# A change to a kernel

A Trainium2 kernel in raw Bass. Each change is traced through the code before it is run; then its result is given, and at the end why.

## The inputs

From the reference program:

~~~python
D_MODEL = 1024
BATCH = 1
SEQ = 1024
DEPTH = 1
PLE_DIM = 256
GRID_W = 64
H_DIFF = 4
DH_DIFF = 64
DV_DIFF = 2 * DH_DIFF
H_NA = 8
DH_NA = 64
WIN_R = 8
WIN_C = 16
N_BUCKETS = 32
MAX_DIST = 128
Q_BLOCK = 128
W_A = H_DIFF * DV_DIFF
W_B = H_NA * DH_NA
D_MIX = W_A + W_B
SPLITS = (
    2 * H_DIFF * DH_DIFF,
    2 * H_DIFF * DH_DIFF,
    W_A,
    W_A,
    W_B,
    W_B,
    W_B,
    W_B,
)
D_IN = sum(SPLITS)
EPS = 1e-6
NEG = -1e30
_first_inputs = first_inputs
_narrow_inputs = first_inputs
DEPTH_2 = 2
SSM_GROUP = 16
N_GROUPS = D_MODEL // SSM_GROUP
SSM_STATE = 64
DT_MIN = 1e-3
DT_MAX = 1e-1
N_HEADS = 8
QK_NOPE = 128
QK_ROPE = 64
V_HEAD = 128
Q_LORA = 384
KV_LORA = 256
ROPE_THETA = 10000.0
SM_SCALE = (QK_NOPE + QK_ROPE) ** -0.5
NEG_INF = -1e30
D_FF = 4 * D_MODEL
N_A_LAYERS = DEPTH_2 // 2
N_B_LAYERS = DEPTH_2 - N_A_LAYERS
DN_ALPHA = (2 * DEPTH_2) ** 0.25
DN_BETA = (8 * DEPTH_2) ** -0.25
LN_EPS = 1e-5
RMS_EPS = 1e-6
_drawn_inputs = setup_inputs
def setup_inputs(seed=0):
    out = dict(first_inputs(seed))
    for name, value in second_inputs(seed + 1).items():
        if name != "x":
            out[name + "_2"] = value
    return out
def setup_inputs(seed=0):
    import zlib
    import numpy as np
    out = dict(_drawn_inputs(seed))
    spreads = {}
    factors = {'ssm_lam_re_2': 8.0,
     'ssm_lam_im_2': 2.829,
     'ssm_log_dt_2': 2.872,
     'ssm_b_re_2': 3.937,
     'ssm_b_im_2': 3.941,
     'ssm_c_re_2': 4.003,
     'ssm_c_im_2': 3.935,
     'kv_norm_g_2': 8.0,
     'q_norm_g_2': 8.0}
    for name, (base, spread) in spreads.items():
        noise = np.random.default_rng([zlib.crc32(name.encode()), seed]).standard_normal(out[name].shape)
        drawn = base * np.exp(spread * noise) if base else spread * noise
        out[name] = __import__('jax').numpy.asarray(drawn.astype(out[name].dtype))
    for name, factor in factors.items():
        out[name] = (out[name] * factor).astype(out[name].dtype)
    return out
~~~

## The kernel

This version passes the check below. Parts that the changes do not touch are left out, as marked.

~~~python
from contextlib import ExitStack
import numpy as np
import concourse.bass as bass
from concourse import mybir
F32 = mybir.dt.float32
F32R = mybir.dt.float32r
I32 = mybir.dt.int32
ALU = mybir.AluOpType
ACT = mybir.ActivationFunctionType
AX_X = mybir.AxisListType.X
P = 128
SEQ = 1024
D = 1024
NT = SEQ // P
KT = D // P
HALF = 512
# ... lines 17 to 21 left out
H_DIFF, DH = 4, 64
# ... lines 23 to 26 left out
N_GROUPS, GCH, NST = 64, 16, 64
# ... lines 28 to 30 left out
N_HEADS, NOPE, ROPE, VH = 8, 128, 64, 128
Q_LORA, KV_LORA = 384, 256
SM_SCALE = float((NOPE + ROPE) ** -0.5)
D_FF = 4096
FB = 256
# ... lines 36 to 46 left out
        self.hi, self.lo = hi, lo
    def at(self, *idx):
        return Pair(self.hi[idx], self.lo[idx])
def f32(ap):
    return ap.bitcast(F32)
def mm3(nc, out, a, b, start, stop):
    nc.tensor.matmul(out, a.hi, b.hi, start=start, stop=False)
    nc.tensor.matmul(out, a.hi, b.lo, start=False, stop=False)
    return nc.tensor.matmul(out, a.lo, b.hi, start=False, stop=stop)
# ... lines 56 to 58 left out
        self.ps = ctx.enter_context(nc.psum_tensor("banks", [P, 8, HALF], F32))
# ... lines 60 to 70 left out
def sems(nc, ctx, prefix, names):
    made = [nc.alloc_semaphore(name=f"{prefix}_{n}") for n in names.split()]
    USED.extend(made)
    return made
# ... lines 75 to 116 left out
class RowNorm:
    def __init__(self, nc, chip, tag, gain, shift, x, dst=None, banks=(4, 5, 6, 7)):
        self.nc, self.chip, self.x, self.dst, self.banks = nc, chip, x, dst, banks
        self.params = gain, shift
        self.gtile = chip.at("gain", 196, [P, D])
        self.btile = chip.at("shift", 200, [P, D])
# ... lines 123 to 125 left out
        (self.landed, self.half, self.aggr, self.var, self.cen, self.root, self.scaled, self.done, self.turned,
         self.hi, self.lo, self.again, self.stored) = sems(
            nc, None, tag, "landed half aggr var cen root scaled done turned hi lo again stored")
    def load(self, sp):
        for dst, src in zip((self.gtile, self.btile), self.params):
            sp.dma_start(dst[:, :], row_bcast(src)).then_inc(self.landed, 16)
    def centre(self, dve, j, src=None):
        v, x = self.nc.vector, self.x
        src = x[:, j, :] if src is None else src
        if j == 0:
            dve.wait_ge(self.landed, 32)
# ... lines 137 to 144 left out
        v.scalar_tensor_tensor(x[:, j, :], src, self.mv[:, j, 0:1], self.gtile[:, :],
                               ALU.subtract, ALU.mult).then_inc(self.cen, 1)
    def take_root(self, pool, j):
        pool.wait_ge(self.var, j + 1)
        self.nc.gpsimd.tensor_tensor(self.rstd[:, j:j + 1], self.rstd[:, j:j + 1], self.chip.neghalf[:, :],
                                     ALU.pow).then_inc(self.root, 1)
    def shift(self, pool, j):
        pool.wait_ge(self.scaled, j + 1)
        self.nc.gpsimd.tensor_tensor(self.x[:, j, :], self.x[:, j, :], self.btile[:, :], ALU.add).then_inc(self.done, 1)
    def finish(self, dve, j):
        dve.wait_ge(self.root, j + 1)
# ... lines 156 to 158 left out
    def root_and_shift(self, pool, j):
        self.take_root(pool, j)
        self.shift(pool, j)
    def scale(self, act, j):
        act.wait_ge(self.root, j + 1)
        act.wait_ge(self.cen, j + 1)
        self.nc.scalar.activation(self.x[:, j, :], self.x[:, j, :], ACT.Copy,
                                  scale=self.rstd[:, j:j + 1]).then_inc(self.scaled, 1)
# ... lines 167 to 170 left out
    def turn(self, pe, j):
        pe.wait_ge(self.done, j + 1)
        if j >= 2:
            pe.wait_ge(self.lo, 2 * j - 2)
        for q in range(2):
            for k in range(4):
                last = self.nc.tensor.transpose(self.bank(j, q)[:, k * P:(k + 1) * P],
                                                self.x[:, j, (4 * q + k) * P:(4 * q + k + 1) * P], self.chip.ident[:, :])
            last.then_inc(self.turned, 1)
    def high_parts(self, act, j):
        for q in range(2):
            act.wait_ge(self.turned, 2 * j + q + 1)
            self.nc.scalar.activation(self.view(self.dst.hi, j, q), self.bank(j, q).rearrange("p (k c) -> p k c", k=4),
                                      ACT.Copy).then_inc(self.hi, 1)
    def rescale(self, act, j):
        act.wait_ge(self.turned, 2 * j + 2)
        self.nc.scalar.mul(self.x[:, j, :], self.x[:, j, :], ALPHA).then_inc(self.again, 1)
    def low_parts(self, dve, j):
        for q in range(2):
            dve.wait_ge(self.hi, 2 * j + q + 1)
            self.nc.vector.tensor_tensor(self.view(self.dst.lo, j, q), self.bank(j, q).rearrange("p (k c) -> p k c", k=4),
                                         f32(self.view(self.dst.hi, j, q)), ALU.subtract).then_inc(self.lo, 1)
def token_rows(t, h, j):
    return t[:, bass.ds(h, 1), :].rearrange("p a (r c) -> p (a c) r", r=NT)[:, j * (P // NT):(j + 1) * (P // NT), :]
class Stream:
    def __init__(self, nc, chip, ctx, tag, kb, kt, cols, sources, per=1):
        self.nc, self.kt, self.cols, self.sources, self.per = nc, kt, cols, sources, per
        size = 4 * kt * cols / KB
        raw, *bufs = kb if isinstance(kb, tuple) else (kb, kb + size, kb + 3 * size)
        self.raw = chip.at(tag + "_raw", raw, [P, kt, cols])
        self.bufs = [chip.pair(f"{tag}_buf{b}", at, [P, kt, cols]) for b, at in enumerate(bufs)]
        self.landed, self.hi, self.split, self.held = sems(nc, ctx, tag, "landed hi split held")
        self.begun = False
    def load(self, eng, n, first=False):
        if not first:
            eng.wait_ge(self.split, n)
        for dst, src in self.sources(self.raw, n):
            eng.dma_start(dst, src).then_inc(self.landed, 16)
# ... lines 209 to 213 left out
    def first_hi(self, act):
        act.wait_ge(self.landed, 16 * self.per)
        self.nc.scalar.activation(self.bufs[0].hi[:, :, :], self.raw[:, :, :], ACT.Copy).then_inc(self.hi, 1)
    def first_lo(self, dve):
        dve.wait_ge(self.hi, 1)
        self.nc.vector.tensor_tensor(self.bufs[0].lo[:, :, :], self.raw[:, :, :], f32(self.bufs[0].hi[:, :, :]),
                                     ALU.subtract).then_inc(self.split, 1)
    def do_split(self, pool, n, b, done=None):
        nc, buf = self.nc, self.bufs[b]
        pool.wait_ge(self.landed, (n + 1) * (16 * self.per))
        if done:
            pool.wait_ge(done[0], done[1])
# ... lines 226 to 233 stand in the diff
            with pool.Fori(0, chunks // 2 - 1) as i:
                for b in range(2):
                    self.do_split(pool, i * 2 + (2 + b), b, (done, i * (2 * units) + (1 + b) * units))
class InPlaceStream:
    def __init__(self, nc, chip, tag, kbs, kt, cols, sources, per):
        self.nc, self.sources, self.per = nc, sources, per
        size = 4 * kt * cols / KB
        self.bufs = [chip.pair(f"{tag}_buf{b}", kb, [P, kt, cols]) for b, kb in enumerate(kbs)]
        self.raws = [chip.at(f"{tag}_raw{b}", kb + size, [P, kt, cols]) for b, kb in enumerate(kbs)]
        self.landed, self.hi, self.split = sems(nc, None, tag, "landed hi split")
        self.begun = False
    def load(self, eng, n, first=False):
        if not first:
            eng.wait_ge(self.landed, 16 * self.per * n)
        for dst, src in self.sources(self.raws[n % 2], n):
            eng.dma_start(dst, src).then_inc(self.landed, 16)
    def first_hi(self, act):
        act.wait_ge(self.landed, 16 * self.per)
        self.nc.scalar.activation(self.bufs[0].hi[:, :, :], self.raws[0][:, :, :], ACT.Copy).then_inc(self.hi, 1)
    def first_lo(self, dve):
        dve.wait_ge(self.hi, 1)
        self.nc.vector.tensor_tensor(self.bufs[0].lo[:, :, :], self.raws[0][:, :, :], f32(self.bufs[0].hi[:, :, :]),
                                     ALU.subtract).then_inc(self.split, 1)
    def do_split(self, pool, n):
        nc, buf, raw = self.nc, self.bufs[n % 2], self.raws[n % 2]
        pool.wait_ge(self.landed, (n + 1) * (16 * self.per))
        nc.gpsimd.tensor_copy(buf.hi[:, :, :], raw[:, :, :]).then_inc(self.hi, 1)
        pool.wait_ge(self.hi, n + 1)
        nc.gpsimd.tensor_tensor(buf.lo[:, :, :], raw[:, :, :], f32(buf.hi[:, :, :]), ALU.subtract).then_inc(self.split, 1)
class Mixers:
    def __init__(self, nc, chip, io):
        self.nc, self.chip, self.io = nc, chip, io
# ... lines 266 to 269 left out
        self.raw = at("winraw", 96, [P, KT, CH])
# ... lines 271 to 316 left out
def stage_mixers(nc, chip, io, ws, x1, x_rows):
# ... lines 318 to 327 left out
    with ExitStack() as ctx:
        s_xin = sems(nc, ctx, "mxx", " ".join(str(j) for j in range(NT)))
        s_win = sems(nc, ctx, "mxw", "0 1 2 3")
        s_sst = sems(nc, ctx, "mxst", "0 1 2 3")
        (s_load, s_const, s_ident, s_pad, s_rpb, s_wide, s_bst, s_gl, s_gs, s_xg, s_v, s_e, s_cm, s_bv, s_sed, s_lam) = sems(
            nc, ctx, "mxc", "load const ident pad rpb wide bst gl gs xg v e cm bv sed lam")
        (s_xs, s_xe, s_xp, s_xn, s_xt, s_xh, s_xl) = sems(nc, ctx, "mxn", "xs xe xp xn xt xh xl")
        (s_whi, s_split, s_p, s_pe, s_sq, s_red, s_rp, s_qn, s_qt, s_qh, s_ql) = sems(
# ... lines 336 to 434 left out
        def _(pool):
            def split(piece):
# ... lines 437 to 456 left out
            def root(g):
                d, rs = dense_before(g), m.rs[:, g % 2, :]
                pool.wait_ge(s_var, 2 * d + 2)
                nc.gpsimd.tensor_tensor(rs[:, 0:1], rs[:, 0:1], chip.neghalf[:, :], ALU.pow).then_inc(s_root, 1)
                pool.wait_ge(s_root, 3 * d + 1)
                nc.gpsimd.tensor_tensor(rs[:, 0:1], rs[:, 0:1], rs[:, 1:2], ALU.mult).then_inc(s_root, 1)
                pool.wait_ge(s_root, 3 * d + 2)
                nc.gpsimd.tensor_tensor(rs[:, 0:1], rs[:, 0:1], m.r[:, g % 2, 0:1], ALU.mult).then_inc(s_root, 1)
# ... lines 465 to 699 left out
        def _(act):
# ... lines 701 to 712 left out
            def taken(n):
# ... lines 714 to 726 left out
                nc.scalar.activation(m.sq[:, a % 2, :, 0:DH], src.rearrange("p (h d) -> p h d", d=DH), ACT.Square,
                                     scale=DH ** -0.5).then_inc(s_sq, 1)
# ... lines 729 to 755 left out
            def squares(g):
                if kind_of(g) == "D":
                    act.wait_ge(s_o, g + 1)
                    nc.scalar.activation(m.at[:, g % 2, 0:P], chip.ps[:, 7, 0:P], ACT.Square, scale=m.r[:, g % 2, 0:1],
                                         accum_out=m.ss[:, g % 2, :]).then_inc(s_ss, 1)
# ... lines 761 to 1037 left out
        self.nc, self.chip, self.ws, self.rows, self.x, self.x_scale, self.norm = nc, chip, ws, rows, x, x_scale, norm
# ... lines 1039 to 1053 left out
        ps, norm = self.chip.ps, self.norm
# ... lines 1055 to 1121 left out
        self.landed, = sems(chip.nc, None, "t5", "landed")
# ... lines 1123 to 1134 left out
def stage_mixer_product(nc, chip, io, ws, yt, x, xt, pt, t, then):
# ... lines 1136 to 1139 left out
    with ExitStack() as ctx:
        s_mm, s_ev, s_tr, s_v, s_e, s_ap, s_bb, s_cc, s_p, s_pn, s_ph, s_pl, s_t, s_hi, s_lo = sems(
# ... lines 1142 to 1178 left out
        def _(pe):
# ... lines 1180 to 1195 left out
            def turn(j):
                if j >= 2:
                    pe.wait_ge(s_lo, 2 * j - 2)
                pe.wait_ge(s_ev, narrow + j + 1)
                for h in range(2):
                    for k in range(4):
                        last = nc.tensor.transpose(bank(j, h)[:, k * P:(k + 1) * P],
                                                   x[:, j, (4 * h + k) * P:(4 * h + k + 1) * P], chip.ident[:, :])
                    last.then_inc(s_t, 1)
# ... lines 1205 to 1278 left out
        def _(dve):
            tiles, lows, embedded, ticks = [0], [0], [0], [0]
# ... lines 1281 to 1289 left out
            def low_parts():
                j = lows[0]
                lows[0] += 1
                for h in range(2):
                    dve.wait_ge(s_hi, 2 * j + h + 1)
                    nc.vector.tensor_tensor(columns(xt.lo, j, h), bank(j, h).rearrange("p (k c) -> p k c", k=4),
                                            f32(columns(xt.hi, j, h)), ALU.subtract).then_inc(s_lo, 1)
# ... lines 1297 to 1302 left out
            def turn():
                if tiles[0] > narrow + lows[0] + 1 or (tiles[0] == narrow + NT and lows[0] < NT):
                    low_parts()
                elif embedded[0] < 4 and tiles[0] == (12, 13, 15, 16)[embedded[0]]:
                    embedding_low()
                elif tiles[0] < narrow + NT:
                    add()
# ... lines 1310 to 1468 left out
def stage_s5(nc, chip, io, t, x, y):
    NB, PB, GB = 8, 4, 8
    n1 = CL + 1
    with ExitStack() as ctx:
# ... lines 1473 to 1486 left out
        kt = chip.at("kt", 138.5, [GCH, GB, P])
# ... lines 1488 to 1620 left out
        def _(act):
# ... lines 1622 to 1641 left out
            def in_columns(b):
                if b >= 2:
                    act.wait_ge(s_kt, b - 1)
                for c in range(2):
                    nc.scalar.activation(bbs[b % 2][c][:, :, :], pairs(t.bb[c], b), ACT.Copy,
                                         scale=(1.0, -1.0)[c]).then_inc(s_bb, 1)
# ... lines 1648 to 1683 left out
        def _(dve):
            def turned(b):
                dve.wait_ge(s_s, b + 1)
                r0, r1 = (pairs(z, b) for z in t.rot)
                S = [chip.ps[:, 6 + c, :].rearrange("p (a n) -> p a n", a=PB) for c in range(2)]
                w = [z[:, :, :] for z in tmp]
                nc.vector.tensor_tensor(w[0], S[0], r0, ALU.mult).then_inc(s_sr, 1)
                nc.vector.tensor_tensor(w[1], S[1], r1, ALU.mult).then_inc(s_sr, 1)
                dve.wait_ge(s_sr, 6 * b + 2)
                nc.vector.tensor_tensor(g[0][:, :, :], w[0], w[1], ALU.subtract).then_inc(s_sr, 1)
                dve.wait_ge(s_sr, 6 * b + 3)
                nc.vector.tensor_tensor(w[0], S[1], r0, ALU.mult).then_inc(s_sr, 1)
                nc.vector.tensor_tensor(w[1], S[0], r1, ALU.mult).then_inc(s_sr, 1)
                dve.wait_ge(s_sr, 6 * b + 5)
                nc.vector.tensor_tensor(g[1][:, :, :], w[0], w[1], ALU.add).then_inc(s_sr, 1)
# ... lines 1699 to 1748 left out
def stage_glu(nc, chip, io, ws, yt, gt, then):
    with ExitStack() as ctx:
# ... lines 1751 to 1755 left out
        def _(sp):
            ws.load_all(sp, KT)
            sp.wait_ge(ws.split, KT)
# ... lines 1759 to 1764 left out
        def _(pe):
            pe.sem_inc(s_pr, 4)
            with pe.Fori(0, KT // 2) as i:
                for b in range(2):
                    pe.wait_ge(ws.split, i * 2 + (b + 1))
# ... lines 1770 to 1779 left out
        def _(act):
            act.sem_inc(s_lo, 2)
            with act.Fori(0, KT // 2) as i:
                for u in range(4):
# ... lines 1784 to 1788 left out
                    nc.scalar.activation(hi.rearrange("p a n -> p (a n)"), pr[:, u % 2, :], ACT.Copy).then_inc(s_hi, 1)
        @block.vector
        def _(dve):
            with dve.Fori(0, KT // 2) as i:
                for u in range(4):
# ... lines 1794 to 1799 left out
                    nc.vector.tensor_tensor(lo, pr[:, u % 2, :], f32(hi), ALU.subtract).then_inc(s_lo, 1)
def stage_mlp(nc, chip, tag, product, w1, w2, xt, x, at1, at2, norm, store=None, latent=None, heads=None):
# ... lines 1802 to 1804 left out
    NB = D_FF // FB
    M = FB // P
    with ExitStack() as ctx:
# ... lines 1808 to 1811 left out
        s_m1, s_relu, s_sq, s_ahi, s_alo, s_m2, s_acc = sems(nc, ctx, tag, "m1 relu sq ahi alo m2 acc")
# ... lines 1813 to 1815 left out
        U1, U2 = 2 * M, 2 * NT
        @block.sync
        def _(sp):
# ... lines 1819 to 1822 left out
            sp.wait_ge(product.ws.split, product.CHUNKS)
# ... lines 1824 to 1830 left out
            if latent is not None:
                sp.wait_ge(s_m1, U1 * (NB - 1))
                latent.load(sp, 0)
                sp.wait_ge(ws2.split, NB)
                sp.wait_ge(s_m2, U2 * NB)
                latent.load(sp, 1)
                sp.wait_ge(s_m2, U2 * (NB + 1))
                heads.load(sp, 0)
            if store is not None:
# ... lines 1840 to 1844 left out
        def _(pool):
            product.pool(pool)
            ws1.do_split(pool, 0, 0)
            for j in range(NT):
                first.root_and_shift(pool, j)
            ws2.do_split(pool, 0, 0, (product.mm, product.narrow + NT))
            ws1.do_split(pool, 1, 1)
            ws2.do_split(pool, 1, 1)
            with pool.Fori(0, NB // 2 - 1) as i:
                for b in range(2):
                    ws1.do_split(pool, i * 2 + (2 + b), b, (s_m1, i * (2 * U1) + (1 + b) * U1))
                    ws2.do_split(pool, i * 2 + (2 + b), b, (s_m2, i * (2 * U2) + (2 + b) * U2))
            if latent is None:
                for j in range(NT - 1):
                    norm.root_and_shift(pool, j)
# ... lines 1860 to 1869 stand in the diff
                    latent.root(pool, j, m)
                if j + 3 < NT:
                    norm.shift(pool, j + 3)
                if j == 4:
                    heads.do_split(pool, 0)
        @block.tensor
        def _(pe):
# ... lines 1877 to 1879 left out
            pe.sem_inc(s_m2, U2)
            def hidden_unit(n, b, u):
                h, m = u // M, u % M
                pe.wait_ge(s_sq, n * U1 + (u + 1))
                for k in range(KT):
                    last = mm3(nc, chip.ps[:, u, :], ws1.bufs[b].at(slice(None), k, slice(m * P, m * P + P)),
                               xt.at(slice(None), k, slice(h * HALF, h * HALF + HALF)), k == 0, k == KT - 1)
                last.then_inc(s_m1, 1)
            def hidden_half(n, b, h):
                if h == 0:
                    pe.wait_ge(ws1.split, n + 1)
                for m in range(M):
                    hidden_unit(n, b, h * M + m)
            def output_unit(n, b, w, bank, begun=False):
                t, c = w // 2, w % 2
                for m in range(M):
                    last = mm3(nc, chip.ps[:, bank, :], a.at(slice(None), m, slice(t * P, t * P + P)),
                               ws2.bufs[b].at(slice(None), m, slice(c * HALF, c * HALF + HALF)),
                               m == 0 and not begun, m == M - 1)
# ... lines 1899 to 1903 left out
            def output_half(n, b, h, at):
                if h == 0:
                    pe.wait_ge(ws2.split, n + 1)
                pe.wait_ge(s_alo, n * U1 + (M * (h + 1) + 2))
# ... lines 1908 to 1910 left out
            def outputs_of(j):
                for c in range(2):
                    pe.wait_ge(s_acc, U2 * (NB - 1) + 2 * j + c + 3)
                    output_unit(NB - 1, 1, 2 * j + c, 6 + c)
            pe.wait_ge(ws1.split, 1)
            pe.wait_ge(product.added, product.narrow + NT - 2)
            pe.wait_ge(first.lo, NT)
            hidden_unit(0, 0, 0)
            first.turn(pe, NT - 2)
            hidden_unit(0, 0, 1)
            first.turn(pe, NT - 1)
            pe.wait_ge(product.added, product.narrow + NT)
            pe.wait_ge(first.lo, 2 * NT)
            hidden_unit(0, 0, 2)
            hidden_unit(0, 0, 3)
            with pe.Fori(0, NB // 2 - 1) as i:
                for b in range(2):
                    for h in range(2):
                        output_half(i * 2 + b, b, h, (i * 2 + b) * U2 + h * NT)
                        hidden_half(i * 2 + (b + 1), 1 - b, h)
            output_half(NB - 2, 0, 0, U2 * (NB - 2))
            hidden_half(NB - 1, 1, 0)
            output_half(NB - 2, 0, 1, U2 * (NB - 2) + NT)
            output_half(NB - 1, 1, 0, U2 * (NB - 1))
            if latent is None:
                hidden_half(NB - 1, 1, 1)
                pe.wait_ge(s_acc, U2 * (NB - 1) + NT + 4)
                for t in (4, 5):
                    rows_so_far(t, 2 * t - 4)
                pe.wait_ge(s_alo, U1 * NB + 2)
                for w in range(NT, U2):
                    output_unit(NB - 1, 1, w, 4 + w % 8 if w < 12 else w - 12, w < 12)
                return
            hidden_unit(NB - 1, 1, M)
# ... lines 1945 to 1955 stand in the diff
            latent.project(pe, 4)
            norm.turn(pe, 6)
            latent.project(pe, 5)
            pe.wait_ge(s_acc, U2 * NB + 4)
            latent.turn(pe, 0)
            latent.turn(pe, 1)
            norm.turn(pe, 7)
            latent.project(pe, 6)
            latent.turn(pe, 2)
            latent.turn(pe, 3)
            latent.project(pe, 7)
            pe.wait_ge(norm.lo, 2 * NT)
            for j in range(4, NT):
                latent.turn(pe, j)
        def hidden(t, u):
            h, m = u // M, u % M
            return t[:, m, h * HALF:(h + 1) * HALF]
        @block.scalar
        def _(act):
            if latent is not None:
# ... lines 1976 to 1978 left out
            def hidden_unit(n, u, freed):
                act.wait_ge(s_m1, n * U1 + (u + 1))
                act.wait_ge(s_alo, n * U1 + (u + 1))
                nc.scalar.activation(r[:, u % 2, :], chip.ps[:, u, :], ACT.Relu).then_inc(s_relu, 1)
                act.wait_ge(s_sq, n * U1 + (u + 5))
                act.wait_ge(s_m2, freed)
                nc.scalar.activation(hidden(a.hi, u), r[:, u % 2, :], ACT.Copy).then_inc(s_ahi, 1)
            with act.Fori(0, NB - 1) as n:
                for u in range(U1):
# ... lines 1988 to 1995 stand in the diff
                hidden_unit(NB - 1, M + 1, U2 * NB)
                for j in range(3, NT - 1):
                    norm.scale(act, j)
                return
            def turned(j):
# ... lines 2001 to 2010 stand in the diff
                latent.scale(act, j, 0)
                latent.squares(act, j, 1)
                latent.scale(act, j, 1)
                if j == 5:
                    latent.high(act, 0)
                    latent.high(act, 1)
                if j + 2 < NT:
                    turned(j + 2)
# ... lines 2019 to 2024 left out
        def _(dve):
            if latent is not None:
# ... lines 2027 to 2030 left out
            def hidden_unit(n, u):
                dve.wait_ge(s_relu, n * U1 + (u + 1))
                nc.vector.tensor_tensor(r[:, u % 2, :], r[:, u % 2, :], chip.ps[:, u, :], ALU.mult).then_inc(s_sq, 1)
                dve.wait_ge(s_ahi, n * U1 + (u + 1))
                nc.vector.tensor_tensor(hidden(a.lo, u), r[:, u % 2, :], f32(hidden(a.hi, u)),
                                        ALU.subtract).then_inc(s_alo, 1)
            def hidden_half(n, h):
                for m in range(M):
                    hidden_unit(n, h * M + m)
            def add(t, c, bank, at):
                dve.wait_ge(s_m2, at + (U2 + 1))
# ... lines 2042 to 2057 left out
            add_half(0, U2 * (NB - 2), {})
            hidden_half(NB - 1, 0)
            dve.wait_ge(s_acc, U2 * (NB - 2) + NT + 4)
            add_half(1, U2 * (NB - 2) + NT, {})
            add_half(0, U2 * (NB - 1), {1: 0, 3: 1})
            if latent is None:
                hidden_unit(NB - 1, M)
                norm.centre(dve, 2)
                hidden_unit(NB - 1, M + 1)
                norm.centre(dve, 3)
                for j in (4, 5):
                    dve.wait_ge(s_m2, U2 * NB + 2 * j + 2)
                    norm.centre(dve, j, chip.ps[:, 2 * j - 4:2 * j - 2, :].rearrange("p a n -> p (a n)"))
                for j in (6, 7):
                    for c in range(2):
                        add(j, c, 2 * (j - 6) + c, U2 * (NB - 1) + 2 * j + c)
                    dve.wait_ge(s_acc, U2 * (NB - 1) + NT + 4 + 2 * (j - 5))
# ... lines 2075 to 2077 left out
            def summed(j):
                for c in range(2):
                    add(j, c, 6 + c, U2 * (NB - 1) + 2 * j + c)
                dve.wait_ge(s_acc, U2 * (NB - 1) + 2 * j + 6)
                norm.centre(dve, j)
            norm.centre(dve, 2)
            hidden_unit(NB - 1, M)
# ... lines 2085 to 2097 stand in the diff
                if j + 2 < NT:
                    norm.low_parts(dve, j + 2)
                if j == 6:
                    latent.low(dve, 2)
                    latent.low(dve, 3)
            for j in range(4, NT):
                latent.low(dve, j)
class Latents:
    WIDTH = (KV_LORA, Q_LORA)
    BANK = (6, 7, 6, 7, 4, 5, 6, 7)
    def __init__(self, nc, chip, io, rows):
        at = chip.at
        self.nc, self.chip, self.io, self.rows = nc, chip, io, rows
        self.w = [chip.pair("kvp", 96, [P, KT, KV_LORA + ROPE]), chip.pair("qp", 136, [P, KT, Q_LORA])]
        self.raw = [at("kvraw", 106, [P, KT, KV_LORA + ROPE]), at("qraw", 148, [P, KT, Q_LORA])]
# ... lines 2113 to 2115 left out
        self.kropet = chip.pair("kropet", 196, [P, 1, SEQ])
        self.ang, self.red, self.rq = (at(f"ang{n}", 120 + n, [P, NT, ROPE // 2]) for n in range(3))
        self.post, self.posf = at("pos", 123, [P, NT], I32), at("posf", 123.25, [P, NT])
        self.freq = at("freq", 123.5, [P, ROPE // 2])
        self.cos, self.sin = at("cos", 204, [P, NT, ROPE // 2]), at("sin", 205, [P, NT, ROPE // 2])
        self.var = at("latvar", 206.75, [P, NT, 2])
# ... lines 2122 to 2129 stand in the diff
        name = ("kv_w_a_2", "q_w_a_2")[m]
        sp.dma_start(self.raw[m][:, :, :], self.io[name].rearrange("(k p) n -> p k n", p=P)).then_inc(self.landed[m], 16)
    def load_small(self, sp):
        io = self.io
        sp.dma_start(self.post[:, :], io["positions_2"].rearrange("(p j) -> p j", j=NT)).then_inc(self.landed[2], 16)
        sp.dma_start(self.freq[:, :], row_bcast(io["c_freq"])).then_inc(self.landed[2], 16)
        sp.dma_start(self.gains[:, 0:2], io["kv_norm_g_2"].rearrange("(k p) -> p k", p=P),
                     allow_slow_non_contiguous=True).then_inc(self.landed[2], 16)
        sp.dma_start(self.gains[:, 2:5], io["q_norm_g_2"].rearrange("(k p) -> p k", p=P),
# ... lines 2139 to 2146 stand in the diff
    def angles(self, dve):
        v, ticks = self.nc.vector, [0]
        def link(ins):
            ticks[0] += 1
            ins.then_inc(self.angled, 1)
            dve.wait_ge(self.angled, ticks[0])
        ang, red, rq = (z[:, :, :] for z in (self.ang, self.red, self.rq))
        half = [P, NT, ROPE // 2]
        dve.wait_ge(self.landed[2], 64)
# ... lines 2156 to 2164 left out
    def waves(self, act):
        act.wait_ge(self.angled, 8)
        self.nc.scalar.activation(self.sin[:, :, :], self.red[:, :, :], ACT.Sin).then_inc(self.waved, 1)
        self.nc.scalar.activation(self.cos[:, :, :], self.red[:, :, :], ACT.Sin, scale=0.5).then_inc(self.waved, 1)
    def cosines(self, dve):
        v, cos = self.nc.vector, self.cos[:, :, :]
        dve.wait_ge(self.waved, 2)
        v.tensor_tensor(cos, cos, cos, ALU.mult).then_inc(self.angled, 1)
        dve.wait_ge(self.angled, 9)
        v.tensor_scalar(cos, cos, -2.0, 1.0, ALU.mult, ALU.add).then_inc(self.angled, 1)
        dve.wait_ge(self.angled, 10)
    def project(self, pe, j):
        for m in range(2):
            width = (KV_LORA + ROPE, Q_LORA)[m]
            if j:
                pe.wait_ge(self.scaled[m], j)
                if m == 0:
                    pe.wait_ge(self.rt_done, 4 * j)
            else:
                pe.wait_ge(self.split, (m + 1) * (KT // 2))
# ... lines 2185 to 2188 left out
    def squares(self, act, j, m):
        w = self.WIDTH[m]
        act.wait_ge(self.made[m], j + 1)
        self.nc.scalar.activation(self.c[m][:, j, :], self.chip.ps[:, 2 + m, 0:w], ACT.Square,
                                  accum_out=self.var[:, j, m:m + 1]).then_inc(self.squared[m], 1)
# ... lines 2194 to 2197 left out
    def root(self, pool, j, m):
        pool.wait_ge(self.even[m], j + 1)
        v = self.var[:, j, m:m + 1]
        self.nc.gpsimd.tensor_tensor(v, v, self.chip.neghalf[:, :], ALU.pow).then_inc(self.rooted[m], 1)
    def scale(self, act, j, m):
        act.wait_ge(self.rooted[m], j + 1)
        self.nc.scalar.activation(self.c[m][:, j, :], self.chip.ps[:, 2 + m, 0:self.WIDTH[m]], ACT.Copy,
                                  scale=self.var[:, j, m:m + 1]).then_inc(self.scaled[m], 1)
    def rope(self, dve, j):
        v = self.nc.vector
        dve.wait_ge(self.scaled[0], j + 1)
        if j:
            dve.wait_ge(self.roped, 2 * j)
        x1, x2 = (self.chip.ps[:, 2, KV_LORA + 32 * h:KV_LORA + 32 * h + 32] for h in range(2))
        cos, sin = self.cos[:, j, :], self.sin[:, j, :]
        for n, (a, by) in enumerate(((x1, cos), (x2, sin), (x1, sin), (x2, cos))):
            v.tensor_tensor(self.rt[n][:, :], a, by, ALU.mult).then_inc(self.rt_done, 1)
        dve.wait_ge(self.rt_done, 4 * j + 4)
        v.tensor_tensor(self.krope[:, j, 0:32], self.rt[0][:, :], self.rt[1][:, :], ALU.subtract).then_inc(self.roped, 1)
        v.tensor_tensor(self.krope[:, j, 32:64], self.rt[2][:, :], self.rt[3][:, :], ALU.add).then_inc(self.roped, 1)
    def parts(self, t, j):
        return t.rearrange("p k (c j) -> p k c j", j=NT)[:, :, :, j]
    def turn(self, pe, j):
        pe.wait_ge(self.scaled[1], j + 1)
        pe.wait_ge(self.roped, 2 * j + 2)
        if j in (2, 3, 6, 7):
            pe.wait_ge(self.lows, 4 * (j - 1 if j < 6 else j - 3))
        bank = self.chip.ps[:, self.BANK[j], :]
        for k in range(Q_LORA // P):
            self.nc.tensor.transpose(bank[:, k * P:(k + 1) * P], self.c[1][:, j, k * P:(k + 1) * P], self.chip.ident[:, :])
        for h in range(2):
            last = self.nc.tensor.matmul(bank[ROPE * h:ROPE * h + ROPE, 3 * P:4 * P], self.krope[:, j, :],
                                         self.chip.ident[:, :], start=True, stop=True)
        last.then_inc(self.turned, 1)
    def high(self, act, j):
        act.wait_ge(self.turned, j + 1)
        bank = self.chip.ps[:, self.BANK[j], :]
        for k in range(Q_LORA // P):
            self.nc.scalar.activation(self.parts(self.cqt.hi[:, k:k + 1, :], j)[:, 0, :], bank[:, k * P:(k + 1) * P],
                                      ACT.Copy, scale=self.gains[:, 2 + k:3 + k]).then_inc(self.highs, 1)
        self.nc.scalar.activation(self.parts(self.kropet.hi, j)[:, 0, :], bank[:, 3 * P:4 * P],
                                  ACT.Copy).then_inc(self.highs, 1)
    def low(self, dve, j):
        bank, v = self.chip.ps[:, self.BANK[j], :], self.nc.vector
        dve.wait_ge(self.highs, 4 * j + 4)
        for k in range(Q_LORA // P):
            hi, lo = (self.parts(t[:, k:k + 1, :], j)[:, 0, :] for t in (self.cqt.hi, self.cqt.lo))
            v.scalar_tensor_tensor(lo, bank[:, k * P:(k + 1) * P], self.gains[:, 2 + k:3 + k], f32(hi),
                                   ALU.mult, ALU.subtract).then_inc(self.lows, 1)
        hi, lo = (self.parts(t, j)[:, 0, :] for t in (self.kropet.hi, self.kropet.lo))
        v.tensor_tensor(lo, bank[:, 3 * P:4 * P], f32(hi), ALU.subtract).then_inc(self.lows, 1)
class HeadWeights:
    def __init__(self, nc, chip, io):
# ... lines 2251 to 2253 left out
        kv, q = [P, KV_LORA // P, NOPE], [P, Q_LORA // P, NOPE + P]
        self.w = [chip.pair("kwp", 160, kv), chip.pair("qwp", 164, q)]
        self.raw = [chip.at("kw", 161, kv), chip.at("qw", 167, q)]
        self.landed, self.hi, self.split = sems(nc, None, "hw", "landed hi split")
# ... lines 2258 to 2264 left out
    def do_split(self, pool, h):
        pool.wait_ge(self.landed, h * 64 + 64)
        for n in range(2):
            self.nc.gpsimd.tensor_copy(self.w[n].hi[:, :, :], self.raw[n][:, :, :]).then_inc(self.hi, 1)
            pool.wait_ge(self.hi, h * 2 + n + 1)
            self.nc.gpsimd.tensor_tensor(self.w[n].lo[:, :, :], self.raw[n][:, :, :], f32(self.w[n].hi[:, :, :]),
                                         ALU.subtract).then_inc(self.split, 1)
class ValueWeights:
# ... lines 2273 to 2276 left out
        self.w, self.raw = chip.pair("vwp", kb, shape), chip.at("vw", kb + 2, shape)
        self.landed, self.hi, self.split = sems(nc, None, "vw", "landed hi split")
# ... lines 2279 to 2282 left out
    def do_split(self, pool, p):
        pool.wait_ge(self.landed, p * 32 + 32)
        self.nc.gpsimd.tensor_copy(self.w.hi[:, :, :, :], self.raw[:, :, :, :]).then_inc(self.hi, 1)
        pool.wait_ge(self.hi, p + 1)
        self.nc.gpsimd.tensor_tensor(self.w.lo[:, :, :, :], self.raw[:, :, :, :], f32(self.w.hi[:, :, :, :]),
                                     ALU.subtract).then_inc(self.split, 1)
    def at(self, k):
        return Pair(*(t[:, k, :, :].rearrange("p a n -> p (a n)") for t in (self.w.hi, self.w.lo)))
def stage_attention(nc, chip, io, latent, heads, ot, then):
    KQ, KV = Q_LORA // P, KV_LORA // P
    cqt, kropet, wp = latent.cqt, latent.kropet, heads.w
    with ExitStack() as ctx:
# ... lines 2295 to 2300 left out
        kt = chip.pair("kt", 16, [P, SEQ])
# ... lines 2302 to 2304 left out
        turn = [chip.at("turn_a", 194, [P, HALF]), chip.at("turn_b", 204, [P, HALF])]
# ... lines 2306 to 2330 left out
        VALUE_BANK = (6, 7, 1, 3)
        def pair_of_tiles(n):
            return v[:, 2 * n:2 * n + 2, :, :].rearrange("p t a n -> p (t a n)")
        @block.sync
        def _(sp):
            values.load(sp, 0)
            for h in range(1, N_HEADS):
                sp.wait_ge(s_nope, 2 * h)
                heads.load(sp, h)
                if h % 2:
                    sp.wait_ge(s_v, h + 1)
# ... lines 2342 to 2358 left out
        def _(pe):
# ... lines 2360 to 2376 left out
            def keys(h, half):
                pe.wait_ge(heads.split, 2 * h + 1)
                last = project(half, lambda k: wp[0].at(slice(None), k, slice(None)), ckvt, KV, half)
                last.then_inc(s_k, 1)
            def rope(h, half):
                pe.wait_ge(heads.split, 2 * h + 2)
# ... lines 2383 to 2390 left out
            def value_tiles(p, half):
                pe.wait_ge(values.split, p + 1)
# ... lines 2393 to 2396 left out
                last.then_inc(s_v, 1)
            def scores(h, t):
                w = (t + 1) * P
                for c0 in range(0, w, HALF):
# ... lines 2401 to 2403 left out
                    mm3(nc, out, qt.at(slice(None), slice(t * P, t * P + P)), kt.at(slice(None), slice(c0, c0 + n)), True, False)
# ... lines 2405 to 2419 left out
            for h in range(N_HEADS):
# ... lines 2421 to 2425 left out
                folded(h, 0)
                nope(h, 1)
                if h % 2 == 0:
                    pe.wait_ge(s_ol, h * NT + NT)
                    value_tiles(h // 2, 0)
                pe.wait_ge(s_kl, 2 * h + 2)
# ... lines 2432 to 2441 stand in the diff
                    for n in range(t + 1):
                        last = nc.tensor.transpose(chip.ps[:, 4 + n // 4, (n % 4) * P:(n % 4 + 1) * P],
# ... lines 2444 to 2451 stand in the diff
                        keys(h + 1, t + 2 - NT)
                    if t:
                        turn_rows(h, t - 1)
                    if t < 2:
                        pe.wait_ge(s_vd, 4 * (h // 2) + 2)
                    pe.wait_ge(s_ol, h * NT + (t + 7))
# ... lines 2458 to 2466 left out
        def _(act):
            for n in range(4):
                act.wait_ge(s_first, n + 1)
                nc.scalar.activation(by_token(ckvt.hi[:, n // 2, :], n % 2), banked(n), ACT.Copy,
                                     scale=latent.gains[:, n // 2:n // 2 + 1]).then_inc(s_chi, 1)
            for n in range(2):
                act.wait_ge(s_first, n + 5)
                for half in range(2):
                    nc.scalar.activation(by_token(turn[half][:, :], n), banked(4 + n)[:, :, half * 64:half * 64 + 64],
                                         ACT.Copy).then_inc(s_turn, 1)
            act.wait_ge(s_mask, 2)
            nc.scalar.activation(mask_r[:, :], mask[:, :], ACT.Copy).then_inc(s_round, 1)
            nc.scalar.activation(ident_r[:, :], chip.ident[:, :], ACT.Copy).then_inc(s_round, 1)
            def key_high(h):
                for half in range(2):
                    act.wait_ge(s_k, 2 * h + half + 1)
                    nc.scalar.activation(kt.hi[:, cols(half)], chip.ps[:, half, :], ACT.Copy).then_inc(s_kh, 1)
            def nope_high(h, half):
                act.wait_ge(s_nope, 2 * h + half + 1)
                nc.scalar.activation(qt.hi[:, cols(half)], chip.ps[:, 2 + half, :], ACT.Copy, scale=SM_SCALE).then_inc(s_qh, 1)
            def rope_high(h, half):
                act.wait_ge(s_fd, 2 * h + half + 1)
                nc.scalar.activation(qrt[:, cols(half)], chip.ps[:, 4 + half, :], ACT.Copy, scale=SM_SCALE).then_inc(s_rh, 1)
# ... lines 2490 to 2493 left out
            def high_part(h, t):
                act.wait_ge(s_ot, h * NT + t + 1)
                nc.scalar.activation(token_rows(ot.hi, h, t), turned_rows(t), ACT.Copy).then_inc(s_oh, 1)
            key_high(0)
            for h in range(N_HEADS):
# ... lines 2499 to 2504 left out
                for t in range(NT):
                    w = min(t + 1, 4) * P
                    act.wait_ge(s_t, h * NT + t + 1)
                    nc.scalar.activation(pt[:, t % 2, 0:w], chip.ps[:, 4, 0:w], ACT.Copy).then_inc(s_ta, 1)
# ... lines 2509 to 2516 left out
        def _(dve):
            for m, (wave, by) in enumerate(((latent.cos, 1.0), (latent.cos, 1.0), (latent.sin, -1.0), (latent.sin, 1.0))):
                nc.vector.tensor_scalar(rotor[:, :, m, :], wave[:, :, :], by, None, ALU.mult).then_inc(s_rotor, 1)
            for n in range(4):
                dve.wait_ge(s_chi, n + 1)
                hi, lo = (by_token(t[:, n // 2, :], n % 2) for t in (ckvt.hi, ckvt.lo))
                nc.vector.scalar_tensor_tensor(lo, banked(n), latent.gains[:, n // 2:n // 2 + 1], f32(hi),
                                               ALU.mult, ALU.subtract).then_inc(s_clo, 1)
# ... lines 2525 to 2528 left out
            def key_low(h):
                for half in range(2):
                    dve.wait_ge(s_kh, 2 * h + half + 1)
                    nc.vector.tensor_tensor(kt.lo[:, cols(half)], chip.ps[:, half, :], f32(kt.hi[:, cols(half)]),
                                            ALU.subtract).then_inc(s_kl, 1)
            def rope_parts(h, half):
                dve.wait_ge(s_rope, 2 * h + half + 1)
                nc.vector.tensor_tensor(parts[:, cols(half)], chip.ps[:, 4 + half, :], turn[half][:, :], ALU.mult).then_inc(s_parts, 1)
            def nope_low(h, half):
                dve.wait_ge(s_qh, 2 * h + half + 1)
                nc.vector.scalar_tensor_tensor(qt.lo[:, cols(half)], chip.ps[:, 2 + half, :], SM_SCALE,
                                               f32(qt.hi[:, cols(half)]), ALU.mult, ALU.subtract).then_inc(s_ql, 1)
            def rope_low(h, half):
# ... lines 2542 to 2551 stand in the diff
                dve.wait_ge(s_mx, h * NT + t + 1)
                nc.vector.tensor_scalar(mx[:, t % 2:t % 2 + 1], mx[:, t % 2:t % 2 + 1], -1.0, None, ALU.mult).then_inc(s_nm, 1)
            def scaled_rows(h, t):
                dve.wait_ge(s_inv, h * NT + t + 1)
                dve.wait_ge(s_o, h * NT + t + 1)
                nc.vector.tensor_scalar(rows[:, t % 2, :], chip.ps[:, 6 + t % 2, 0:P], inv[:, t % 2:t % 2 + 1], None,
                                        ALU.mult).then_inc(s_rows, 1)
            def low_part(h, t):
                dve.wait_ge(s_oh, h * NT + t + 1)
                hi, lo = (token_rows(o, h, t) for o in (ot.hi, ot.lo))
                nc.vector.tensor_tensor(lo, turned_rows(t), f32(hi), ALU.subtract).then_inc(s_ol, 1)
            key_low(0)
            for h in range(N_HEADS):
                rope_parts(h, 0)
                if h:
                    low_part(h - 1, NT - 1)
                rope_parts(h, 1)
                nope_low(h, 0)
# ... lines 2570 to 2581 stand in the diff
                    dve.wait_ge(s_ex, h * NT + t + 1)
                    nc.vector.reciprocal(inv[:, t % 2:t % 2 + 1], z[:, t % 2:t % 2 + 1]).then_inc(s_inv, 1)
                    if t >= 4:
                        dve.wait_ge(s_t, h * NT + t + 1)
# ... lines 2586 to 2591 stand in the diff
                if h + 1 < N_HEADS:
                    key_low(h + 1)
            low_part(N_HEADS - 1, NT - 1)
def build(nc, io):
    with ExitStack() as ctx:
        chip = Chip(nc, ctx)
# ... lines 2598 to 2620 left out
        after = chip.pair("h2t", 0, [P, KT, SEQ])
        latent, heads = Latents(nc, chip, io, after), HeadWeights(nc, chip, io)
# ... lines 2623 to 2682 left out
~~~

## The check

Each version is built for the chip and then run in the instruction-level simulator with its race detector on. The run must end, and the outputs must be finite and agree with the reference within bounds. A version can fail by a data race, a semaphore race, a deadlock, NaN or inf, wrong values, a read of memory that it has not written, or a refusal by the build. The simulator fills memory that was never written with NaN and refuses most reads of bytes that still belong to an earlier tile.

## Change 1, to the kernel above

~~~diff
--- before.py
+++ after.py
@@ -226,8 +226,11 @@
             pool.sem_inc(self.held, 1)
         nc.gpsimd.tensor_copy(buf.hi[:, :, :], self.raw[:, :, :]).then_inc(self.hi, 1)
         pool.wait_ge(self.hi, n + 1)
-        nc.gpsimd.tensor_tensor(buf.lo[:, :, :], self.raw[:, :, :], f32(buf.hi[:, :, :]),
-                                ALU.subtract).then_inc(self.split, 1)
+        per = max(1, self.kt // 4)
+        for k in range(0, self.kt, per):
+            hi, lo, raw = (t[:, k:k + per, :] for t in (buf.hi, buf.lo, self.raw))
+            ins = nc.gpsimd.tensor_tensor(lo, raw, f32(hi), ALU.subtract)
+        ins.then_inc(self.split, 1)
     def split_all(self, pool, chunks, done, units):
         self.do_split(pool, 1, 1)
         if chunks > 2:
@@ -1860,10 +1863,16 @@
                 norm.take_root(pool, NT - 1)
                 return
             latent.do_split(pool, 0)
-            for j in range(3):
-                norm.root_and_shift(pool, j)
-            latent.do_split(pool, 1)
-            for j in range(NT):
+            norm.root_and_shift(pool, 0)
+            latent.low_parts(pool, 1)
+            norm.root_and_shift(pool, 1)
+            norm.take_root(pool, 2)
+            latent.root(pool, 0, 0)
+            norm.shift(pool, 2)
+            norm.take_root(pool, 3)
+            latent.root(pool, 0, 1)
+            norm.shift(pool, 3)
+            for j in range(1, NT):
                 if j + 3 < NT:
                     norm.take_root(pool, j + 3)
                 for m in range(2):
@@ -1945,11 +1954,12 @@
             norm.turn(pe, 0)
             hidden_unit(NB - 1, 1, M + 1)
             pe.wait_ge(s_acc, U2 * (NB - 1) + NT + 4)
-            norm.turn(pe, 1)
             pe.wait_ge(s_sq, U1 * NB + 4)
             for j in range(4):
+                pe.wait_ge(norm.lo, 2 * j + 2)
                 latent.project(pe, j)
                 if j == 0:
+                    norm.turn(pe, 1)
                     pe.wait_ge(s_alo, U1 * NB + 2)
                 outputs_of(j + 4)
                 norm.turn(pe, j + 2)
@@ -1988,8 +1998,11 @@
                     hidden_unit(n, u, n * U2 + NT * (u // M + 1))
             for u in range(M):
                 hidden_unit(NB - 1, u, U2 * (NB - 1) + NT)
-            for j in range(2):
-                norm.scale(act, j)
+            if latent is not None:
+                latent.high_parts(act, 1)
+            norm.scale(act, 0)
+            if latent is None:
+                norm.scale(act, 1)
             hidden_unit(NB - 1, M, U2 * NB)
             if latent is None:
                 norm.scale(act, 2)
@@ -2001,10 +2014,17 @@
                 norm.high_parts(act, j)
                 norm.rescale(act, j)
             turned(0)
+            hidden_unit(NB - 1, M + 1, U2 * NB)
+            norm.scale(act, 1)
+            latent.squares(act, 0, 0)
             norm.scale(act, 2)
-            hidden_unit(NB - 1, M + 1, U2 * NB)
+            latent.scale(act, 0, 0)
+            latent.squares(act, 0, 1)
+            norm.scale(act, 3)
+            latent.scale(act, 0, 1)
             turned(1)
-            for j in range(NT):
+            turned(2)
+            for j in range(1, NT):
                 latent.squares(act, j, 0)
                 if j + 3 < NT:
                     norm.scale(act, j + 3)
@@ -2085,13 +2105,14 @@
             norm.low_parts(dve, 0)
             hidden_unit(NB - 1, M + 1)
             norm.centre(dve, 3)
-            norm.low_parts(dve, 1)
             for j in range(NT):
                 if 4 <= j + 3 < NT:
                     summed(j + 3)
                 latent.mean(dve, j, 0)
                 latent.mean(dve, j, 1)
                 latent.rope(dve, j)
+                if j == 0:
+                    norm.low_parts(dve, 1)
                 if j == 5:
                     latent.low(dve, 0)
                     latent.low(dve, 1)
@@ -2122,8 +2143,9 @@
         self.gains = at("latgains", 206.875, [P, 5])
         self.rt = [at(f"krt{n}", 207.1875 + n / 8, [P, ROPE // 2]) for n in range(4)]
         self.landed = sems(nc, None, "latld", "kv q small")
-        (self.whi, self.split, self.angled, self.waved, self.turned, self.highs, self.lows, self.roped,
-         self.rt_done) = sems(nc, None, "lat", "whi split angled waved turned highs lows roped rt")
+        (self.split, self.angled, self.waved, self.turned, self.highs, self.lows, self.roped,
+         self.rt_done) = sems(nc, None, "lat", "split angled waved turned highs lows roped rt")
+        self.whi = sems(nc, None, "latwhi", "kv q")
         self.made, self.squared, self.even, self.rooted, self.scaled = (
             sems(nc, None, f"lat{name}", "kv q") for name in ("made", "squared", "even", "rooted", "scaled"))
     def load(self, sp, m):
@@ -2139,8 +2161,13 @@
                      allow_slow_non_contiguous=True).then_inc(self.landed[2], 16)
     def do_split(self, pool, m):
         pool.wait_ge(self.landed[m], 16)
-        self.nc.gpsimd.tensor_copy(self.w[m].hi[:, :, :], self.raw[m][:, :, :]).then_inc(self.whi, 1)
-        pool.wait_ge(self.whi, m + 1)
+        self.nc.gpsimd.tensor_copy(self.w[m].hi[:, :, :], self.raw[m][:, :, :]).then_inc(self.whi[m], 1)
+        self.low_parts(pool, m)
+    def high_parts(self, act, m):
+        act.wait_ge(self.landed[m], 16)
+        self.nc.scalar.activation(self.w[m].hi[:, :, :], self.raw[m][:, :, :], ACT.Copy).then_inc(self.whi[m], 1)
+    def low_parts(self, pool, m):
+        pool.wait_ge(self.whi[m], 1)
         for k in range(0, KT, 2):
             hi, lo, raw = (t[:, k:k + 2, :] for t in (self.w[m].hi, self.w[m].lo, self.raw[m]))
             self.nc.gpsimd.tensor_tensor(lo, raw, f32(hi), ALU.subtract).then_inc(self.split, 1)
@@ -2432,10 +2459,10 @@
                 pe.wait_ge(s_ql, 2 * h + 1)
                 pe.wait_ge(s_rl, 2 * h + 1)
                 scores(h, 0)
-                pe.wait_ge(s_ql, 2 * h + 2)
                 scores(h, 1)
                 folded(h, 1)
                 if h % 2 == 0:
+                    pe.wait_ge(s_ql, 2 * h + 2)
                     value_tiles(h // 2, 1)
                 for t in range(NT):
                     pe.wait_ge(s_ex, h * NT + t + 1)
@@ -2444,8 +2471,10 @@
                                                    s[:, t % 2, n * P:(n + 1) * P], chip.ident[:, :])
                     last.then_inc(s_t, 1)
                     if t + 2 == 4:
+                        pe.wait_ge(s_ql, 2 * h + 2)
                         pe.wait_ge(s_rl, 2 * h + 2)
-                        pe.wait_ge(s_vd, 4 * (h // 2) + 4)
+                    if t + 2 in (4, 5):
+                        pe.wait_ge(s_vd, 4 * (h // 2) + t + 1)
                     if t + 2 < NT:
                         scores(h, t + 2)
                     elif h + 1 < N_HEADS:
@@ -2542,10 +2571,9 @@
                 dve.wait_ge(s_rh, 2 * h + half + 1)
                 nc.vector.scalar_tensor_tensor(qrt[ROPE:P, cols(half)], chip.ps[ROPE:P, 4 + half, :], SM_SCALE,
                                                f32(qrt[ROPE:P, cols(half)]), ALU.mult, ALU.subtract).then_inc(s_rl, 1)
-            def value_copies(p, half):
-                dve.wait_ge(s_v, 2 * p + half + 1)
-                for n in range(2 * half, 2 * half + 2):
-                    nc.vector.tensor_copy(pair_of_tiles(n), chip.ps[:, VALUE_BANK[n], :]).then_inc(s_vd, 1)
+            def value_copy(p, n):
+                dve.wait_ge(s_v, 2 * p + n // 2 + 1)
+                nc.vector.tensor_copy(pair_of_tiles(n), chip.ps[:, VALUE_BANK[n], :]).then_inc(s_vd, 1)
             def maximum(h, t):
                 dve.wait_ge(s_sc, h * NT + t + 1)
                 nc.vector.reduce_max(mx[:, t % 2:t % 2 + 1], wide(t), axis=mybir.AxisListType.X).then_inc(s_mx, 1)
@@ -2570,12 +2598,10 @@
                 rope_low(h, 0)
                 nope_low(h, 1)
                 if h % 2 == 0:
-                    value_copies(h // 2, 0)
+                    value_copy(h // 2, 0)
+                    value_copy(h // 2, 1)
                 maximum(h, 0)
                 maximum(h, 1)
-                rope_low(h, 1)
-                if h % 2 == 0:
-                    value_copies(h // 2, 1)
                 for t in range(NT):
                     if t:
                         scaled_rows(h, t - 1)
@@ -2586,6 +2612,10 @@
                         nc.vector.tensor_copy(pt[:, t % 2, HALF:(t + 1) * P], chip.ps[:, 5, 0:(t - 3) * P]).then_inc(s_td, 1)
                     if t + 2 < NT:
                         maximum(h, t + 2)
+                    if t == 0:
+                        rope_low(h, 1)
+                    if t < 2 and h % 2 == 0:
+                        value_copy(h // 2, 2 + t)
                     if t:
                         low_part(h, t - 1)
                 scaled_rows(h, NT - 1)
~~~

### Trace

1. Hunks in order.
- `Stream.do_split`: the low part is cut into slices of `kt`, and only the last increments `split`.
- MLP pool: `latent.do_split(pool, 1)` becomes `low_parts(pool, 1)`, and the first three roots and shifts interleave with `latent.root(0, m)`.
- MLP PE: `norm.turn(pe, 1)` moves after `project(0)`, with a new wait on `norm.lo`.
- MLP ACT (two hunks): `latent.high_parts(act, 1)` added, scales and turns reordered, loop from 1.
- MLP DVE: `low_parts(1)` moves after `rope(0)`.
- Latents (two hunks): `whi` becomes two semaphores, and `high_parts`/`low_parts` are split out.
- Attention PE (two hunks): the `s_ql` wait moves, and the `s_vd` wait is split by tile.
- Attention DVE (three hunks): single `value_copy` calls; `rope_low(h,1)` and copies 2, 3 move into the t loop.

2. Stream slices. With kt=8, per=2: k=0,2,4,6. With kt=2 (ws2, M=2), per=1: k=0,1. All planes are covered. `split` still rises by one per chunk. Can the last slice's increment precede an earlier slice's write? The Trainium skill's GPSIMD page says each core starts N+1 only after finishing its own share of N, and an instruction completes when all eight cores have drained. So completion of the last slice covers the earlier ones, for PE's read and for the DMA that refills `raw`. The slices are disjoint and all read `buf.hi` after `pool.wait_ge(self.hi, n + 1)`. Closed.

3. Latent weights. `qp` is at 136 with 8*384*4 = 12 KiB per part: hi 136-148, lo 148-160. `qraw` is at 148, so low is computed in place over raw. ACT reads raw and writes hi, then increments `whi[1]`; pool waits `whi[1]` >= 1 before overwriting, so the write after read is ordered. `whi[0]` is raised by pool alone and `whi[1]` by ACT alone. `split` gets 4 for m=0 and then 4 for m=1 in pool order; `project` j=0 waits 4 and 8. Matches.

4. Does ACT write 136-148 too early? It waits `landed[1]`, and sp issues that load only after `ws2.split` NB and `s_m2` U2*NB. With the initial U2, that is all outputs through block NB-2. The ws2 placement is left out. The lines do show that `qraw` was loaded under this same gate, and buffer 0's last user is block NB-2. `heads.load`, at 160 and above, waits one block more, which fits buffer 1 there. Nothing printed puts a later reader in 136-148.

5. Can ACT hang at `high_parts`? `s_m2` U2*NB needs `output_half(NB-2,0,1)`, which needs block NB-2's lows and DVE adds. ACT has already issued units 0 and 1 of NB-1, so DVE's `hidden_half(NB-1,0)` finishes and `add_half(1)` follows. No dependence on later ACT work. Closed.

6. Start of the tail, by hand.
- Pool: split(0), root 0, shift 0 (scaled 1 from ACT `scale(0)`), low_parts(1), root 1, shift 1 (scaled 2).
- ACT: high_parts, scale 0, unit M, turned(0), unit M+1, scale 1.
- PE: unit M, turn 0 (done 1), unit M+1.
- DVE: centre 2, unit M, low_parts(0), unit M+1, centre 3.
ACT's turned(0) needs PE turn 0, which needs shift 0. Unit M+1 needs DVE, which needs hi 2. Scale 1 needs root 2, after low_parts(1), whose `whi[1]` is already up. No cycle.

7. Project 0 onward. PE waits lo 2, split 8 and s_sq U1*NB+4, so banks 2 and 3 have been read by relu and the multiply. ACT squares(0,0), scale 2 (root 3, cen 3). Pool take_root 2, latent.root(0,0) after DVE mean, shift 2 (scaled 3), take_root 3, root(0,1), shift 3. ACT latent.scale(0,0), squares(0,1), scale 3 (root 4, available once shift 2 is done), latent.scale(0,1). DVE mean(0,1) needs squares(0,1), which needs rooted[0] from mean(0,0). Chain closes. ACT then turned(1), whose PE turn 1 needs done 2, and turned(2).

8. PE before turn 2: s_alo U1*NB+2, then `outputs_of(4)` waits s_acc U2*(NB-1)+11 and +12. The initial 4 plus first-half adds give +12. Turn 2 waits done 3 and lo 2. DVE after rope(0) does low_parts(1) (hi 4) and low_parts(2) (hi 6), both fed by ACT turned(1), turned(2). No DVE result after rope(0) is needed for turn 2. Closed.

9. Was `project(1)` left without tile 1's low parts? The old order put low_parts(1) before mean(0), so `scaled` >= 1 implied it. That implication is gone, but `pe.wait_ge(norm.lo, 2 * j + 2)` gives lo 4. For `project(4)`, outside the loop: low_parts(4) ends DVE trip 2, before mean(3), and `scaled` >= 4 needs mean(3). Closed. Trip 1: ACT squares(1,0), scale 4 (root 5 from summed(4)), then turned(3). PE turn 3 has done 4 and lo 4. Last norm turn, 7, keeps its place and count.

10. The latent-None path: ACT does scale 0, scale 1, unit M, scale 2 as before. Unchanged.

11. Attention, the removed `s_ql` 2h+2. Tiles 1, 2 and 3 read columns 128-511 of `qt`, all in half 0, covered by s_ql 2h+1. Tile 4 (columns 512-639) is scored at t=2, after the moved wait. Widths: t=1 is 256, t=3 is 512, t=5 is 768. The score bank map is left out. The two-bank alternating layout implied by VALUE_BANK and the waits reaches bank 3 only at tile 5. `value_tiles(half 1)` writes banks 1 and 3, and keeps both the s_kl and the s_ql wait for even heads.

12. `s_vd`. At t=2, scores(4) waits 4p+3, copy n=2, which freed bank 1. At t=3, scores(5) waits 4p+4, copy n=3, bank 3. Output reads: tiles 0-3 need pairs 0 and 1, covered by 4p+2. Tile 4 needs pair 2, awaited at t=2. Tile 6 needs pair 3, awaited at t=3. Odd heads find these already met. Closed.

13. Later `rope_low(h,1)`. It reads bank 5. The transposes at t=0..3 use `4 + n // 4` = bank 4 only; bank 5 starts at t=4, after PE's s_rl 2h+2 wait at t=2. Bank 4 is covered by s_rl 2h+1. DVE issues rope_low(h,1) at t=0, after maximum(h,2), which needs only scores(h,2) from PE trip 0. Its s_rh 2h+2 needs folded(h,1), issued before the loop. Copy 2 at t=0 and copy 3 at t=1 need s_v 2p+2, also before the loop. PE at t=2 waits for DVE work of t=0, and at t=3 for t=1. No cycle, and `s_vd` order stays 0,1,2,3.

14. Overall. No fault found. The riskiest new access is ACT's write of `qp` hi and pool's in-place low over `qraw`, closed by `pool.wait_ge(self.whi[m], 1)` and the gated load. Next is `project(1)`, closed by the new `norm.lo` wait. The remaining doubt is in left-out placements and score banks, so the forecast is a pass.

Verdict before the run: it passes the check (chance of passing: 82 in 100).

### Result

The version passed the check. It also gave the right result on a Trainium2 chip.

## Why change 1 passed

A near version failed with a data race:

~~~text
RaceCondition: Single-core race (core 0)
WRITE(h2t_hi_178_15215) without proper synchronization with prior op READ(h2t_hi_178_15215) which is PE instruction #12461, but this WRITE is only synchronized with PE instructions through #12435.
Prior Instruction I-17436 :  PE Matmult out=[dt.float32@banks_set+1024:[[4096, 128], [1, 320]]] in=[dt.float32r@kvp_lo_181_15218_set:[[2560, 128], [1, 320]], dt.float32r@h2t_hi_178_15215_set+128:[[8192, 128], [1, 128]]] start_tensor_calc=False stop_tensor_calc=False tile_size=(128, 128) tile_position=(0, 0) 
[cut]
~~~

From that version to this one:

~~~diff
--- before.py
+++ after.py
@@ -1957,4 +1957,5 @@
             pe.wait_ge(s_sq, U1 * NB + 4)
             for j in range(4):
+                pe.wait_ge(norm.lo, 2 * j + 2)
                 latent.project(pe, j)
                 if j == 0:
~~~

The easiest place to break is PE's `latent.project(pe, 1)`. It reads tile 1 of `h2t`, which ACT's `turned(1)` and DVE's `norm.low_parts(dve, 1)` write. The change moves both writes later: ACT issues `turned(1)` only after `latent.scale(act, 0, 1)`, and DVE does `low_parts(1)` after `latent.rope(dve, 0)`. The waits inside `project(1)`, `scaled[m]` >= 1 and `rt_done` >= 4, can therefore be met while tile 1 is still unwritten. `norm.turn(pe, 2)` in front of it asks only for `lo` >= 2.

`pe.wait_ge(norm.lo, 2 * j + 2)` asks for 4 at j = 1. DVE reaches 4 only after both halves of `low_parts(1)`, and these wait for `hi` 3 and 4.

The near version differs by that line alone. Its message names the reader: a Matmult into `banks_set+1024` (bank 2), 320 wide, with `kvp_lo` and `h2t_hi` at `+128`, which is tile 1 in the kv product of `project(1)`. The later WRITE of `h2t_hi` is likely ACT's `high_parts` copy for tile 1; the message does not name its engine. The rule comes from the code and the message: with no barrier between the two, a reader on another engine must wait on a semaphore that implies the write. This version passed in the simulator and was also right on the chip.

The trace in hindsight. The forecast was right. Step 9 decided it: it asks whether `project(1)` lost the ordering that `scaled` >= 1 used to imply, and closes it with `lo` 4. Its later case also recounts: `low_parts(4)` ends DVE trip 2, before `mean(3)`. Step 14 ranked this second, behind the `qp` split; the near run shows that the `norm.lo` wait carries a real race.

Steps 4 and 11 rested partly on left-out lines: the ws2 placement and the score bank map. The pass shows no conflict there in the simulator, and the chip run gave right values.

To carry over. When a reordering moves a producer's copies behind the instructions whose semaphores used to imply them, recheck each reader's waits for the first trips, and see that some wait counts the moved write itself or implies it.
